# A change to a kernel

A Trainium2 kernel in raw Bass. Each change is traced through the code before it is run; then its result is given, and at the end why.

## The inputs

From the reference program:

~~~python
D_MODEL = 1024
BATCH = 1
SEQ = 256
DEPTH = 1
MLA_HEADS = 16
MLA_Q_RANK = 256
MLA_KV_RANK = 256
MLA_NOPE_DIM = 64
MLA_ROPE_DIM = 32
MLA_QK_DIM = MLA_NOPE_DIM + MLA_ROPE_DIM
MLA_V_DIM = D_MODEL // MLA_HEADS
ROPE_THETA = 10000.0
DIFF_HEADS = 8
DIFF_QK_DIM = 64
DIFF_V_DIM = D_MODEL // DIFF_HEADS
N_EXPERTS = 16
CAPACITY_FACTOR = 2
EXPERT_FF = 2 * D_MODEL
Q_BLOCK = 128
EPS = 1e-6
IN_COLS = (
    MLA_Q_RANK,
    MLA_KV_RANK,
    MLA_ROPE_DIM,
    DIFF_HEADS * 2 * DIFF_QK_DIM,
    DIFF_HEADS * 2 * DIFF_QK_DIM,
    DIFF_HEADS * DIFF_V_DIM,
    D_MODEL,
    D_MODEL,
)
IN_WIDTH = sum(IN_COLS)
HEAD_DIM = 64
CONV_HEADS = 4
ATTN_HEADS = 8
SGU_HEADS = 4
CONV_W = CONV_HEADS * HEAD_DIM
ATTN_W = ATTN_HEADS * HEAD_DIM
SGU_W = SGU_HEADS * HEAD_DIM
D_MIX = CONV_W + ATTN_W + SGU_W
D_IN_PROJ = 3 * CONV_W + 3 * ATTN_W + 2 * SGU_W
CONV_WIDTH = 3
CHUNK = 128
D_FF = 4 * D_MODEL
PLE_DIM = 256
_drawn_inputs = setup_inputs
def setup_inputs(seed=0):
    out = dict(first_inputs(seed))
    for name, value in second_inputs(seed + 1).items():
        if name != "x":
            out[name + "_2"] = value
    return out
def setup_inputs(seed=0):
    import zlib
    import numpy as np
    out = dict(_drawn_inputs(seed))
    spreads = {}
    factors = {'b_gate': 6.916,
     'mla_q_norm_w': 8.0,
     'mla_kv_norm_w': 8.0,
     'mla_q_hnorm_w': 8.0,
     'mla_k_hnorm_w': 8.0,
     'diff_q_hnorm_w': 3.999,
     'diff_k_hnorm_w': 4.744,
     'diff_lambda': 4.988,
     'diff_subln_w': 4.263,
     'ffn_norm_w': 3.595,
     'q_norm_g_2': 112.314,
     'k_norm_g_2': 200.0,
     'sgu_norm_g_2': 42.639,
     'sgu_b_2': 32.473,
     'norm3_g_2': 200.0,
     'norm2_g_2': 6.393,
     'p_2': 4.335,
     'w_ple_gate_2': 6.155,
     'w_ple_proj_2': 4.344}
    for name, (base, spread) in spreads.items():
        noise = np.random.default_rng([zlib.crc32(name.encode()), seed]).standard_normal(out[name].shape)
        drawn = base * np.exp(spread * noise) if base else spread * noise
        out[name] = __import__('jax').numpy.asarray(drawn.astype(out[name].dtype))
    for name, factor in factors.items():
        out[name] = (out[name] * factor).astype(out[name].dtype)
    return out
~~~

## The kernel

This version passes the check below. Parts that the changes do not touch are left out, as marked.

~~~python
from contextlib import ExitStack
import math
import concourse.bass as bass
import concourse.mybir as mybir
F32 = mybir.dt.float32
F32R = mybir.dt.float32r
I32 = mybir.dt.int32
ALU = mybir.AluOpType
ACT = mybir.ActivationFunctionType
AX = mybir.AxisListType.X
P = 128
T = 256
HALVES = T // P
# ... lines 14 to 24 left out
EXPERTS, CAP, FF = 16, 32, 2048
# ... lines 26 to 33 left out
OWN_SLOTS, SLOT = 8, 2048
# ... lines 35 to 42 left out
DENSE_SLOTS = 5
WBUFS = OWN_SLOTS - DENSE_SLOTS
DMA_SCRATCH = 1024
SBUF_BASE = DMA_SCRATCH + 128
# ... lines 47 to 65 left out
RSQRT_MAGIC = float(0x5F3759DF)
def hybrid_blocks(nc, t):
    ctx = ExitStack()
    with ctx:
        used = [SBUF_BASE]
        def sb(name, shape, dt=F32):
            v = nc.alloc_sbuf_tensor_at(name, shape, dt, offset=used[0]).ap()
            used[0] += (math.prod(shape[1:]) * 4 + 31) // 32 * 32
            return v
        def sem(name):
            return ctx.enter_context(nc.semaphore(name))
        spare_slot = sb("spare_slot", [P, WIDE])
        ring_at = used[0]
        ring = sb("ring", [P, OWN_SLOTS, SLOT])
        w_split = nc.alloc_sbuf_tensor_at("w_split", [P, WBUFS, 2, SLOT // 2], F32R,
                                          offset=ring_at + DENSE_SLOTS * SLOT * 4).ap()
        xs = sb("xs", [P, HALVES, D])
        xn = sb("xn", [P, HALVES, D])
        hT_at = used[0]
        hT_hi, hT_lo = sb("hT_hi", [P, KT, T], F32R), sb("hT_lo", [P, KT, T], F32R)
        hT_f = nc.alloc_sbuf_tensor_at("hT_f", [P, KT, T], F32, offset=hT_at).ap()
        hT_slot = nc.alloc_sbuf_tensor_at("hT_slot", [P, WIDE], F32, offset=hT_at).ap()
        ident = sb("ident", [P, P])
        ones = sb("ones", [P, P])
# ... lines 90 to 98 stand in the diff
        stat = sb("stat", [P, 640])
        arena_at = used[0]
        arena = sb("arena", [P, 25 * 1024])
        ps = ctx.enter_context(nc.psum_tensor("ps", [P, 8, 512], F32))
        psf = ps[:, :, :].rearrange("p b n -> p (b n)")
        def at(off, *shape):
            n = math.prod(shape)
            v = arena[:, off:off + n]
            names = "abcd"[:len(shape)]
            if len(shape) > 1:
                v = v.rearrange(f"p ({' '.join(names)}) -> p {' '.join(names)}", **dict(zip(names, shape)))
            return v
        def split_at(name, off, *shape):
            return nc.alloc_sbuf_tensor_at(name, [P, *shape], F32R, offset=arena_at + off * 4).ap()
        K = 1024
# ... lines 114 to 122 left out
        cT = [split_at(n, 18 * K + 1152 + i * K, 2, RT, T) for i, n in enumerate(("cT_hi", "cT_lo"))]
# ... lines 124 to 131 left out
        kr = at(24 * K + 832, HALVES, ROPE)
        posb = at(14 * K, 4, T)
        posi = at(15 * K, 3, T).bitcast(I32)
        EXPERT_RING = 2 * K
        hid_g = at(22 * K, FCOL)
        hid = at(22 * K + 512, FCOL)
        hidT = at(23 * K, 4, P)
        xe = at(23 * K + 512, KT, CAP)
        gated = at(23 * K + 768, HALVES, P)
        scat = at(24 * K, T)
        ye = at(24 * K + 256, DCOL)
        onehot = at(24 * K + 512, HALVES, CAP)
# ... lines 144 to 150 stand in the diff
        sgu_in = at(0, SG, P)
        p_in = at(512, HALVES, PLE)
        wsT = at(0, SG, P)
        pT = [split_at(n, 512 + i * 512, PLE // P, T) for i, n in enumerate(("pT_hi", "pT_lo"))]
        p_f = at(1536, PLE // P, T)
        yT = [split_at(n, (18 + i * 2) * K, KT, T) for i, n in enumerate(("yT_hi", "yT_lo"))]
        a_bT = at(4 * K, 2, T)
        a_hT = at(4 * K + 512, 2, T)
        root_row = at(6 * K, T)
        diag = at(6 * K + 256, T)
        conv = at(5 * K, 2, T + CONVW - 1)
        conv_y = at(5 * K + 520, T)
# ... lines 163 to 175 left out
        fT = [split_at(n, i * 8 * K, DFF // P, T) for i, n in enumerate(("fT_hi", "fT_lo"))]
# ... lines 177 to 186 left out
        sums = [stat[:, 88 + 4 * i:92 + 4 * i] for i in range(2)]
        rec = [stat[:, 96 + 4 * i:100 + 4 * i] for i in range(2)]
        lam, lam_s = stat[:, 104:105], stat[:, 106:108]
        qk_w, qk_w2 = stat[:, 126:127], stat[:, 125:126]
        freq = stat[:, 108:124]
        posc_f = stat[:, 128:136]
        nw = [stat[:, 440 + 64 * i:504 + 64 * i] for i in range(3)]
        ss_kr = stat[:, 232:234]
        ss_d, rstd_d = stat[:, 16:48], stat[:, 48:80]
        ss_o, rstd_o = stat[:, 272:288], stat[:, 288:304]
        rmax, rsum, rinv = stat[:, 304:306], stat[:, 306:308], stat[:, 308:310]
        rstd_0 = stat[:, 310:312]
# ... lines 199 to 205 stand in the diff
        chunk_used, tail_loaded = sem("chunk_used"), sem("tail_loaded")
        split_hi, split_lo, tile_used = sem("split_hi"), sem("split_lo"), sem("tile_used")
        x_loaded, norm_w_loaded = sem("x_loaded"), sem("norm_w_loaded")
        vec_loaded, small_loaded = sem("vec_loaded"), sem("small_loaded")
        late_loaded, pw_raw = sem("late_loaded"), sem("pw_raw")
        gate_bias_loaded = sem("gate_bias_loaded")
        masks_ready = sem("masks_ready")
        vec_done, vec_ready = sem("vec_done"), sem("vec_ready")
        ffn_vec_ready = sem("ffn_vec_ready")
        pw_done, pw_ready = sem("pw_done"), sem("pw_ready")
        tr_done, hi_ready, lo_ready = sem("tr_done"), sem("hi_ready"), sem("lo_ready")
        sq_act, rstd_ready = sem("sq_act"), sem("rstd_ready")
        xn_dve, xn_act, x_ready = sem("xn_dve"), sem("xn_act"), sem("x_ready")
        block_dve, block_act = sem("block_dve"), sem("block_act")
        sq_ready, sq_read = sem("sq_ready"), sem("sq_read")
        c_sq, c_norm = sem("c_sq"), sem("c_norm")
        cT_done, cT_hi, cT_lo = sem("cT_done"), sem("cT_hi"), sem("cT_lo")
        dqk_ready, qk_ready = sem("dqk_ready"), sem("qk_ready")
        lam_in, lam_exp = sem("lam_in"), sem("lam_exp")
        angle_ready, trig_ready = sem("angle_ready"), sem("trig_ready")
        gate_in, gate_ready = sem("gate_in"), sem("gate_ready")
        hT_done, hT_evac, hS_done, hS_read = sem("hT_done"), sem("hT_evac"), sem("hS_done"), sem("hS_read")
        max_ready, exp_done, prob_ready = sem("max_ready"), sem("exp_done"), sem("prob_ready")
        hP_done, hP_evac, hO_done, hO_evac = sem("hP_done"), sem("hP_evac"), sem("hO_done"), sem("hO_evac")
# ... lines 230 to 236 stand in the diff
        xe_ready, silu_done, hid_ready = sem("xe_ready"), sem("silu_done"), sem("hid_ready")
        hidT_done, hidT_ready, ye_ready = sem("hidT_done"), sem("hidT_ready"), sem("ye_ready")
        gated_ready, scat_done, scat_ready = sem("gated_ready"), sem("scat_done"), sem("scat_ready")
        bank_scattered, e_scatter, moe_added = sem("bank_scattered"), sem("e_scatter"), sem("moe_added")
        diag_ready, row_done, row_read, conv_read = sem("diag_ready"), sem("row_done"), sem("row_read"), sem("conv_read")
        gelu_done, v_ready = sem("gelu_done"), sem("v_ready")
        qk2_ready, qkT2_done, qkT2_evac = sem("qk2_ready"), sem("qkT2_done"), sem("qkT2_evac")
        z_done, left_ready, taken_ready = sem("z_done"), sem("left_ready"), sem("taken_ready")
        stick_cleared, left_read, w_ready = sem("stick_cleared"), sem("left_read"), sem("w_ready")
        wT_done, wT_ready, qk_w2_ready = sem("wT_done"), sem("wT_ready"), sem("qk_w2_ready")
        yb_done, y_conv, y_pair, y_gate = sem("yb_done"), sem("y_conv"), sem("y_pair"), sem("y_gate")
# ... lines 248 to 252 left out
        dve_step, act_step, pool_step = sem("dve_step"), sem("act_step"), sem("pool_step")
# ... lines 254 to 299 left out
        def dense_freed(slot):
            r = RING_TURN[slot // 2]
            last = EXPERTS * EXPERT_CHUNKS - 1
            return T1_RELEASES + last - (turn(last) - r) % TURNING + 1
        ALL_EXPERTS = T1_RELEASES + EXPERTS * EXPERT_CHUNKS
# ... lines 305 to 308 left out
        SET = {"A": 0, "B": 4, "C": 1}
        def pieces(name):
            cols = COLS[name]
            n = -(-cols // 512)
            width = cols // n if cols % 512 and cols % 512 < 256 else 512
            return [(c, min(width, cols - c)) for c in range(0, cols, width)]
        def pset(s, h, n=D):
            return psf[:, 512 * SET[s] + h * D:512 * SET[s] + h * D + n]
        def cut_up(name):
            return pieces(name)[0][1] < 512 < COLS[name]
        def two_pieces(src):
            return src.rearrange("p (j c) -> p j c", j=2)[:, :, 0:C_COLS // 2]
# ... lines 321 to 327 stand in the diff
        CORNERS = [(j, h) for j in range(2) for h in range(HALVES)]
        block = ctx.enter_context(nc.Block())
        @block.sync
        def _(sp):
            x_dram = t["x"][0].rearrange("(h p) d -> p h d", p=P)
            sp.dma_start(xs[:, :, :], x_dram).then_inc(x_loaded, 16)
            def load(i):
                slot = i % DENSE_SLOTS
                if i >= n_first and i - DENSE_SLOTS < n_first:
                    sp.wait_ge(chunk_used, dense_freed(slot))
                elif i >= DENSE_SLOTS:
                    sp.wait_ge(split_lo, 2 * (i - DENSE_SLOTS + 1))
# ... lines 340 to 397 left out
            with sp.Fori(1, EXPERTS // PAIR) as pair_i:
# ... lines 399 to 403 left out
            for i, (j, h) in enumerate(CORNERS):
# ... lines 405 to 416 left out
            return EVACS.index(name) + 1
        def half_complete(engine, name, h):
            if h == 0:
                engine.wait_ge(half_done, HALVES_APART.index(name) + 1)
            else:
                engine.wait_ge(tile_used, done(name))
        def corner_complete(engine, name, i):
            if i < len(CORNERS) - 1:
                engine.wait_ge(corner_done, list(CLOSED).index(name) * (len(CORNERS) - 1) + i + 1)
            else:
                engine.wait_ge(tile_used, done(name))
        def corner(name, i):
# ... lines 429 to 434 stand in the diff
            def step(ins):
                count[0] += 1
                ins.then_inc(pool_step, 1)
                pool.wait_ge(pool_step, count[0])
            def mask(buf, fill_in, fill_out, op, pattern, mult):
                step(pool.memset(buf[:, :], fill_in))
                pool.affine_select(out=buf[:, :], in_=buf[:, :], compare_op=op, fill=fill_out, base=0,
                                   pattern=pattern, channel_multiplier=mult).then_inc(masks_ready, 1)
            mask(ident, 0.0, 1.0, ALU.not_equal, [[-1, P]], 1)
            step(pool.memset(raw_mask, 0.0))
            step(pool.affine_select(out=raw_mask, in_=raw_mask, compare_op=ALU.is_gt, fill=-2.0 ** 126, base=1 - P,
                                    pattern=[[1, P]], channel_multiplier=1))
            step(pool.tensor_scalar(never[:, :], raw_mask, 1.0, None, ALU.mult))
            pool.tensor_scalar(ident_r[:, :], ident[:, :], 1.0, None, ALU.mult).then_inc(masks_ready, 1)
            pool.memset(ones[:, :], 1.0).then_inc(masks_ready, 1)
            pool.iota(slot_ids[:, :], pattern=[[1, CAP]], base=1, channel_multiplier=0, allow_small_or_imprecise_dtypes=True).then_inc(masks_ready, 1)
            for i in range(HR):
                f = pool.memset(freq[:, i:i + 1], INV_FREQ[i])
            f.then_inc(masks_ready, 1)
# ... lines 454 to 459 stand in the diff
                pool.tensor_tensor(xn[:, h, :], dq[:, h, :], dq[:, h, :], ALU.mult).then_inc(od_sums, 1)
            pool.wait_ge(od_root, 1)
            for h in range(HALVES):
                od = dq[:, h, :].rearrange("p (n d) -> p n d", d=DV)
                r = rstd_o[:, h * DHEADS:(h + 1) * DHEADS]
                step(pool.tensor_tensor(od, od, r.unsqueeze(2).to_broadcast([P, DHEADS, DV]), ALU.mult))
                step(pool.tensor_tensor(od, od, wl.unsqueeze(1).to_broadcast([P, DHEADS, DV]), ALU.mult))
            pool.sem_inc(od_ready, 1)
            pool.wait_ge(gate_ready, 3)
            cols = slice(D // 2, D)
            pool.tensor_tensor(dq[:, :, cols], dq[:, :, cols], gb[:, :, cols], ALU.mult).then_inc(od_gated, 1)
            pool.wait_ge(hP_done, DHEADS + HEADS)
            step(pool.memset(router_w, 0.0))
            step(pool.tensor_tensor(router_w[:, :, 0:EXPERTS], router[:, :, :],
                                    vec[:, VEC["ffn_norm_w"]:VEC["ffn_norm_w"] + KT].unsqueeze(2).to_broadcast([P, KT, EXPERTS]),
                                    ALU.mult))
            step(pool.tensor_tensor(group_sum, ident[:, 0:EXPERTS], ident[:, CAP:CAP + EXPERTS], ALU.add))
            step(pool.tensor_tensor(group_sum, group_sum, ident[:, 2 * CAP:2 * CAP + EXPERTS], ALU.add))
            pool.tensor_tensor(group_sum, group_sum, ident[:, 3 * CAP:3 * CAP + EXPERTS], ALU.add).then_inc(router_w_ready, 1)
            pool.wait_ge(gather_done, 1)
            pool.wait_ge(pw_raw, 3)
            step(pool.affine_select(out=wsT, in_=wsT, compare_op=ALU.is_ge, fill=0.0, base=0, pattern=[[0, SG], [1, P]],
                                    channel_multiplier=-1))
# ... lines 483 to 485 left out
            pool.wait_ge(moe_added, 4 * EXPERTS + 4)
# ... lines 487 to 492 left out
        def _(act):
# ... lines 494 to 503 left out
            def square_half():
                act.activation(xn[:, 0, :], xs[:, 0, :], ACT.Square, accum_out=ss_x[:, 0:1]).then_inc(sq_act, 1)
# ... lines 506 to 508 left out
            def high_stage(s, base, weight, kts=range(KT)):
                for kt in kts:
# ... lines 511 to 513 left out
                    act.activation(hT_hi[:, kt, :], ps[:, base + kt // 2, (kt % 2) * T:(kt % 2 + 1) * T], ACT.Copy,
# ... lines 515 to 533 left out
            act.activation(xn[:, 1, :], xs[:, 1, :], ACT.Square, accum_out=ss_x[:, 1:2])
# ... lines 535 to 541 left out
            for j in range(2):
                for h in range(HALVES):
                    act.activation(sq[:, (2 * j + h) * RANK:(2 * j + h + 1) * RANK], c_sb[:, h, j * RANK:(j + 1) * RANK], ACT.Square,
                                   accum_out=ss_c[:, 2 * j + h:2 * j + h + 1]).then_inc(c_sq, 1)
            for h in range(HALVES):
                act.activation(sq[:, D + h * ROPE:D + (h + 1) * ROPE], c_sb[:, h, 2 * RANK:C_COLS], ACT.Square,
                               accum_out=ss_kr[:, h:h + 1]).then_inc(c_sq, 1)
# ... lines 549 to 609 left out
            for i in range(DHEADS + 1):
# ... lines 611 to 626 left out
                if i >= 1:
                    u = i - 1
                    act.wait_ge(max_ready, u + 1)
                    for j in range(4):
                        e = act.activation(diff_scores[u % 3][:, j, :], diff_scores[u % 3][:, j, :], ACT.Exp,
                                           bias=mxn[u % 2][:, j:j + 1], accum_out=sums[u % 2][:, j:j + 1])
# ... lines 633 to 638 left out
            for i in range(HEADS + 1):
# ... lines 640 to 650 left out
                if i >= 1:
# ... lines 652 to 654 left out
                    for h in range(HALVES):
                        e = act.activation(scores[u % 2][:, h, :], ps[:, 5, h * T:(h + 1) * T], ACT.Exp,
                                           bias=mxn[u % 2][:, h:h + 1], scale=QK ** -0.5, accum_out=sums[u % 2][:, h:h + 1])
# ... lines 658 to 674 left out
            for i, (j, h) in enumerate(CORNERS):
                cols = slice(j * 512, (j + 1) * 512)
                act.wait_ge(x_ready, i + 1)
                square = act.activation(xn[:, h, cols], xs[:, h, cols], ACT.Square, accum_out=ss_corner[:, h, j:j + 1])
# ... lines 679 to 686 left out
            for h in range(HALVES):
                e = act.activation(logit[:, h, :], ps[:, 4, h * EXPERTS:(h + 1) * EXPERTS], ACT.Exp, bias=rmax[:, h:h + 1],
# ... lines 689 to 696 left out
            with act.Fori(0, EXPERTS // PAIR) as pair_i:
# ... lines 698 to 822 left out
            for i, (j, h) in enumerate(CORNERS):
# ... lines 824 to 827 left out
        def _(dve):
            count = [0]
            def step(ins):
                count[0] += 1
                ins.then_inc(dve_step, 1)
                dve.wait_ge(dve_step, count[0])
            def roots(ss, out, n, dim, ready=None, between=None):
                v, a, y = nw[0][:, 0:n], nw[1][:, 0:n], nw[2][:, 0:n]
                step(dve.tensor_scalar(v, ss, 1.0 / dim, EPS, ALU.mult, ALU.add))
                step(dve.tensor_scalar(a.bitcast(I32), v.bitcast(I32), 1, None, ALU.logical_shift_right))
                step(dve.tensor_scalar(y.bitcast(I32), a.bitcast(I32), -1.0, RSQRT_MAGIC, ALU.mult, ALU.add))
                step(dve.tensor_scalar(v, v, -0.5, None, ALU.mult))
                for k in range(3):
                    step(dve.tensor_tensor(a, y, y, ALU.mult))
                    step(dve.tensor_tensor(a, a, v, ALU.mult))
                    last = dve.scalar_tensor_tensor(out if k == 2 else y, a, 1.5, y, ALU.add, ALU.mult)
# ... lines 844 to 848 left out
            def square_half():
                step(dve.scalar_tensor_tensor(xn[:, 1, :], xs[:, 1, :], 1.0, xs[:, 1, :], ALU.mult, ALU.mult,
                                              accum_out=ss_x[:, 1:2]))
# ... lines 852 to 867 left out
            def low_stage(s, base, weight, kts=range(KT)):
                for kt in kts:
                    if kt % 2 == 0:
                        dve.wait_ge(hi_ready, KT * STAGES.index(s) + kt + 2)
                    src = ps[:, base + kt // 2, (kt % 2) * T:(kt % 2 + 1) * T]
# ... lines 873 to 889 left out
            dve.wait_ge(vec_done, 1)
# ... lines 891 to 901 left out
            dve.wait_ge(vec_done, 2)
# ... lines 903 to 920 left out
            for i, (op, c) in enumerate(((ALU.arith_shift_right, 12), (ALU.bitwise_and, 4095))):
# ... lines 922 to 933 left out
            def distances(h):
# ... lines 935 to 937 left out
                step(dve.scalar_tensor_tensor(posb[:, 2, :], posb[:, 2, :], 4096.0, posb[:, 3, :], ALU.mult, ALU.add))
# ... lines 939 to 947 left out
            step(dve.tensor_scalar(turns, ang, 1.0 / (2 * math.pi), ROUND, ALU.mult, ALU.add))
            step(dve.tensor_scalar(turns, turns, -ROUND, None, ALU.add))
            for c in TWO_PI_PARTS:
                step(dve.scalar_tensor_tensor(ang, turns, -c, ang, ALU.mult, ALU.add))
            step(dve.tensor_scalar(sin_a, ang, PI_BELOW, -PI_BELOW, ALU.min, ALU.max))
            step(dve.tensor_scalar(ang, ang, math.pi / 2, None, ALU.add))
            step(dve.tensor_scalar(tmp, ang, math.pi, -2 * math.pi, ALU.is_gt, ALU.mult))
            step(dve.tensor_tensor(ang, ang, tmp, ALU.add))
# ... lines 956 to 963 left out
            dve.tensor_reduce(lam_s, lam_t, AX, ALU.add).then_inc(lam_in, 1)
            step(dve.tensor_tensor(rows("mla_q_hnorm_w")[:, 0:NOPE], rows("mla_q_hnorm_w")[:, 0:NOPE],
                                   rows("mla_k_hnorm_w")[:, 0:NOPE], ALU.mult))
            def head_sums(n, src, out):
                dve.wait_ge(sq_ready, n + 1)
                dve.tensor_reduce(out, src, AX, ALU.add).then_inc(sq_read, 1)
# ... lines 970 to 972 left out
            def diff_scale(buf):
                v = buf.rearrange("p h (n d) -> p (h n) d", d=DQK)
                dve.tensor_tensor(v, v, rstd_d.unsqueeze(2).to_broadcast([P, 2 * HEADS, DQK]), ALU.mult).then_inc(dqk_ready, 1)
            def rotate(x1, x2, cos, sin, t1, t2, third=None):
# ... lines 977 to 982 left out
                if third in (None, 2):
                    step(dve.tensor_tensor(x2, x2, cos, ALU.mult))
                    step(dve.tensor_tensor(x2, x2, t1, ALU.add))
            def rope(third):
                q4 = q.rearrange("p h (n d) -> p h n d", d=QK)
                full = [P, HALVES, HEADS, HR]
                rotate(q4[:, :, :, NOPE:NOPE + HR], q4[:, :, :, NOPE + HR:QK], cos_t.unsqueeze(2).to_broadcast(full),
                       sin_t.unsqueeze(2).to_broadcast(full), *rope_t, third=third)
# ... lines 991 to 1011 left out
            step(dve.tensor_scalar(lam, lam_s[:, 0:1], LAM_INIT, lam_s[:, 1:2], ALU.add, ALU.subtract))
            dve.wait_ge(trig_ready, 1)
            sin_t, cos_t = (trig[:, i, :].rearrange("p (h i) -> p h i", h=HALVES) for i in (4, 5))
            step(dve.tensor_tensor(kr, c_sb[:, :, 2 * RANK:C_COLS],
                                   rows("mla_k_hnorm_w")[:, NOPE:QK].unsqueeze(1).to_broadcast([P, HALVES, ROPE]), ALU.mult))
# ... lines 1017 to 1028 left out
            step(dve.tensor_tensor(ss_k.rearrange("p (h n) -> p h n", h=HALVES), ss_k.rearrange("p (h n) -> p h n", h=HALVES),
                                   ss_kr.unsqueeze(2).to_broadcast([P, HALVES, HEADS]), ALU.add))
# ... lines 1031 to 1042 left out
            step(dve.tensor_tensor(qh, qh, rstd_q.unsqueeze(2).to_broadcast([P, n_heads, QK]), ALU.mult))
            low_parts("dv", 5, 7)
            step(dve.tensor_tensor(qh, qh, rows("mla_q_hnorm_w").unsqueeze(1).to_broadcast([P, n_heads, QK]), ALU.mult))
# ... lines 1046 to 1048 left out
            def gate_bias(name, g, h):
                dve.wait_ge(tile_used, done(name))
                dve.scalar_tensor_tensor(g[:, h, :], pset(SETS[name], h), rstd_0[:, h:h + 1], bgate,
                                         ALU.mult, ALU.add).then_inc(gate_in, 1)
            for i in range(1, DHEADS + 2):
                if i - 1 < DHEADS:
# ... lines 1055 to 1059 left out
                    for m in range(2):
                        dve.scalar_tensor_tensor(s[:, 2 * m:2 * m + 2, :].rearrange("p h k -> p (h k)"),
                                                 dist.rearrange("p h k -> p (h k)"), -2.0 ** (-8.0 * (u + 1) / DHEADS),
                                                 ps[:, 5 + m, :], ALU.mult, ALU.add).then_inc(hS_read, 1)
# ... lines 1064 to 1085 left out
                if i == 5 or i == 6:
                    kh = kf[:, i - 5, :].rearrange("p (n d) -> p n d", d=QK)[:, :, 0:NOPE]
                    r = rstd_k[:, (i - 5) * HEADS:(i - 4) * HEADS]
                    dve.tensor_tensor(kh, kh, r.unsqueeze(2).to_broadcast([P, HEADS, NOPE]), ALU.mult).then_inc(qk_ready, 1)
                if i == 7:
                    wide = [P, HALVES, HEADS, ROPE]
                    dve.tensor_tensor(kf.rearrange("p h (n d) -> p h n d", d=QK)[:, :, :, NOPE:QK],
                                      kr.unsqueeze(2).to_broadcast(wide),
                                      rstd_k.rearrange("p (h n) -> p h n", h=HALVES).unsqueeze(3).to_broadcast(wide),
# ... lines 1095 to 1103 left out
            for i in range(1, HEADS + 3):
# ... lines 1105 to 1141 left out
                if i == 6:
                    dve.wait_ge(od_sums, HALVES)
                    step(dve.tensor_reduce(ss_o, sq.rearrange("p (n d) -> p n d", d=DV), AX, ALU.add))
                if i == 7:
                    roots(ss_o, rstd_o, 2 * DHEADS, DV, od_root)
            for i in range(2):
# ... lines 1148 to 1151 left out
                dve.tensor_tensor(ga[:, :, c], ga[:, :, c], dq[:, :, c], ALU.add).then_inc(merged_ready, 1)
            low_stage("merge", 0, None)
            low_parts("out", 3)
            def add_product(name):
                for h in range(HALVES):
                    half_complete(dve, name, h)
                    dve.tensor_tensor(xs[:, h, :], pset(SETS[name], h), xs[:, h, :], ALU.add).then_inc(x_ready, 1)
            def add_corner(name, i):
                j, h = CORNERS[i]
                x = xs[:, h, j * 512:(j + 1) * 512]
                corner_complete(dve, name, i)
                dve.tensor_tensor(x, corner(name, i), x, ALU.add).then_inc(x_ready, 1)
            for i in range(3):
                add_corner("out", i)
            for b in (0, 1):
                dve.wait_ge(tr_done, 4 * TRANSPOSED.index("ffn") + b + 1)
                dve.tensor_copy(hT_f[:, 2 * b:2 * b + 2, :], ps[:, b, :].rearrange("p (k t) -> p k t", k=2)).then_inc(router_dve, 1)
            add_corner("out", 3)
            dve.wait_ge(sq_act, 2)
# ... lines 1171 to 1183 stand in the diff
            for h in range(HALVES):
                dve.tensor_scalar(aff[:, h, :], logit[:, h, :], rinv[:, h:h + 1], None, ALU.mult).then_inc(aff_ready, 1)
            dve.wait_ge(affT_done, 1)
            r0 = ps[0:EXPERTS, 5, 0:T]
            src = r0
            for k in range(CAP // 8):
                step(dve.max(top8[:, k, :], src))
                if k + 1 < CAP // 8:
# ... lines 1192 to 1207 stand in the diff
            with dve.Fori(0, EXPERTS // PAIR) as pair_i:
                for j_e in range(PAIR):
                    e = pair_i * PAIR + j_e
                    for h in range(HALVES):
                        dve.tensor_scalar(onehot[:, h, :], slot_ids[:, :], slot_t[:, h, bass.ds(e, 1)], None,
                                          ALU.is_equal).then_inc(onehot_ready, 1)
                    dve.wait_ge(scat_done, e + 1)
                    for h in range(HALVES):
                        dve.tensor_scalar(gated[:, h, :].rearrange("p (j s) -> p j s", s=CAP),
                                          slot_ids[:, :].unsqueeze(1).to_broadcast([P, P // CAP, CAP]), slot_t[:, h, bass.ds(e, 1)], aff[:, h, bass.ds(e, 1)],
                                          ALU.is_equal, ALU.mult).then_inc(gated_ready, 1)
                    dve.wait_ge(gather_done, e + 1)
                    w = ffn_vec[:, :].unsqueeze(2).to_broadcast([P, KT, CAP])
                    dve.tensor_tensor(xe, ps[:, 1, 0:KT * CAP].rearrange("p (k s) -> p k s", k=KT), w, ALU.mult).then_inc(xe_ready, 1)
# ... lines 1222 to 1225 left out
                    for j in range(4):
# ... lines 1227 to 1231 left out
                        dve.tensor_tensor(xv, ps[:, 4 + j, :].rearrange("p (h d) -> p h d", h=HALVES), xv, ALU.add
# ... lines 1233 to 1239 left out
            dve.wait_ge(moe_added, 4 * EXPERTS + 4)
# ... lines 1241 to 1244 left out
            for h in range(HALVES):
                dve.tensor_scalar(diag[:, h * P:(h + 1) * P], ident[:, :], rstd_x[:, h:h + 1], None, ALU.mult).then_inc(diag_ready, 1)
# ... lines 1247 to 1252 left out
            def scaled_qk(h):
                n = slice(2 * SHEADS * h, 2 * SHEADS * (h + 1))
                dve.tensor_tensor(qk2[:, h, :].rearrange("p (n d) -> p n d", d=SHD),
                                  pset(SETS["qk2"], h).rearrange("p (n d) -> p n d", d=SHD),
                                  rstd_d[:, n].unsqueeze(2).to_broadcast([P, 2 * SHEADS, SHD]), ALU.mult).then_inc(qk2_ready, 1)
# ... lines 1258 to 1283 left out
            def gating_scale():
                roots(ss_d[:, 0:2 * SG], rstd_d[:, 0:2 * SG], 2 * SG, SGU // SG)
                v = cv2.rearrange("p h (n d) -> p (h n) d", d=SGU // SG)
                step(dve.tensor_tensor(v, v, rstd_d[:, 0:2 * SG].unsqueeze(2).to_broadcast([P, 2 * SG, SGU // SG]), ALU.mult))
                dve.tensor_tensor(cv2, cv2, rows("sgu_norm_g_2").unsqueeze(1).to_broadcast([P, HALVES, SGU]),
                                  ALU.mult).then_inc(cv_ready, 1)
            def gated_unit():
                dve.wait_ge(sv_done, 1)
                for g in range(SG):
# ... lines 1293 to 1295 left out
                    dve.scalar_tensor_tensor(yc[:, :, g * w:(g + 1) * w], s, b, u2[:, :, g * w:(g + 1) * w], ALU.add,
# ... lines 1297 to 1300 left out
            r2 = root_row.unsqueeze(1).to_broadcast([P, 2, T])
# ... lines 1302 to 1310 left out
            def convolution(ct):
# ... lines 1312 to 1315 left out
                for j in range(1, CONVW):
                    step(dve.scalar_tensor_tensor(conv_y, conv[:, ct, j:j + T], w[j], conv_y, ALU.mult, ALU.add))
                step(dve.tensor_tensor(conv_y, conv_y, a_bT[:, ct, :], ALU.mult))
                split_y(conv_y.unsqueeze(1), MIXED_AT["conv"][ct], y_conv)
            def stick_weights(p):
                dve.wait_ge(left_ready, p + 1)
                dve.tensor_tensor_scan(stick, left[p % 2], whole_stick, 0.0, ALU.mult, ALU.add).then_inc(left_read, 1)
# ... lines 1323 to 1328 left out
            def split_pair(p):
                dve.wait_ge(yb_done, p + 1)
                split_y(ps[:, 3, 0:T].unsqueeze(1), MIXED_AT["pair"][p], y_pair)
# ... lines 1332 to 1390 left out
            def add_down(i):
# ... lines 1392 to 1394 left out
                dve.scalar_tensor_tensor(x, corner("down", i), rstd_2[:, h:h + 1], x, ALU.mult, ALU.add).then_inc(x_ready, 1)
# ... lines 1396 to 1409 left out
            for i, (j, h) in enumerate(CORNERS):
# ... lines 1411 to 1413 left out
                dve.tensor_tensor(gate2[:, h, cols], xs[:, h, cols], gate2[:, h, cols], ALU.add).then_inc(out_ready, 1)
        @block.tensor
        def _(pe):
# ... lines 1417 to 1421 left out
            def transpose_bank(src, base, b, halves):
                for h in halves:
                    for kt in (2 * b, 2 * b + 1):
                        m = pe.transpose(ps[:, base + b, (kt % 2) * T + h * P:(kt % 2) * T + (h + 1) * P],
                                         src[:, h, kt * P:(kt + 1) * P], ident[:, :])
                return m
            def transposes(s, src, base, ready=None):
                for h in range(HALVES):
                    if ready is not None:
                        ready(h)
                    for b in range(4):
                        m = transpose_bank(src, base, b, [h])
# ... lines 1434 to 1437 left out
            def tiles(name, left, kts=None, piece=None, ready=None):
                parts = list(enumerate(pieces(name)))
# ... lines 1440 to 1473 left out
            def opening(name, left, ready, bank_free):
# ... lines 1475 to 1478 left out
                for i, (j, h) in enumerate(CORNERS):
# ... lines 1480 to 1488 left out
            def closing(name, left, ready=None, between=None):
                first_kt = TILES[name] - CLOSED[name]
                for i, (j, h) in enumerate(CORNERS):
# ... lines 1492 to 1512 left out
            def tiles_T(name, kts=None, ready=None):
                for kt in kts if kts is not None else range(TILES[name]):
# ... lines 1515 to 1519 left out
                    def pass_T(ct, part_w, left, start, stop):
                        return pe.matmul(ps[:, SET[SETS[name]] + ct // 2, (ct % 2) * T:(ct % 2 + 1) * T],
                                         w[:, part_w, ct * P:(ct + 1) * P], left[:, kt, :], start=start, stop=stop,
                                         skip_group_check=True)
# ... lines 1524 to 1532 left out
            def keep_clock(bank, n):
                for _ in range(n):
                    pe.matmul(ps[:, bank, 0:P], ident[:, :], ident[:, :], start=True, stop=True)
# ... lines 1536 to 1539 left out
            keep_clock(7, WARM_START)
# ... lines 1541 to 1543 left out
            pe.transpose(ps[:, 4, 0:KT], vec_rows[0:KT, :], ident[0:KT, 0:KT]).then_inc(vec_done, 1)
# ... lines 1545 to 1547 left out
            for r in range(IN_ROWS):
                pe.transpose(ps[:, 0, NVEC + r * IN_CHUNKS:NVEC + (r + 1) * IN_CHUNKS], ffn_rows[:, r::IN_ROWS],
                             ident[0:IN_CHUNKS, 0:IN_CHUNKS])
            pe.transpose(ps[:, 0, 0:NVEC], vec_rows[:, :], ident[0:NVEC, 0:NVEC]).then_inc(vec_done, 1)
# ... lines 1552 to 1556 left out
            for j in range(2):
                for kt in range(RT):
                    for h in range(HALVES):
                        c0 = j * RANK + kt * P
                        m = pe.transpose(ps[:, 4 + j, kt * T + h * P:kt * T + (h + 1) * P], c_sb[:, h, c0:c0 + P], ident[:, :])
# ... lines 1562 to 1575 left out
            def diff_probs(u):
# ... lines 1577 to 1579 left out
                for kb in range(2):
                    for h in range(HALVES):
                        m = pe.transpose(ps[:, 7, kb * T + h * P:kb * T + (h + 1) * P],
                                         diff_scores[u % 3][:, h, kb * P:(kb + 1) * P], ident[:, :])
# ... lines 1584 to 1594 left out
            def diff_transposes(u):
# ... lines 1596 to 1599 left out
                for j, buf in enumerate((dq, dk)):
                    for h in range(HALVES):
                        m = pe.transpose(ps[:, 4, j * T + h * P:j * T + (h + 1) * P], buf[:, h, u * P:(u + 1) * P], ident[:, :])
# ... lines 1603 to 1629 left out
            for i in range(HEADS + 3):
                if i < HEADS:
# ... lines 1632 to 1635 left out
                    for j, buf in enumerate((q, kf)):
                        for h in range(HALVES):
                            m = pe.transpose(ps[0:QK, 4, j * T + h * P:j * T + (h + 1) * P], buf[:, h, i * QK:(i + 1) * QK], ident[:, :])
# ... lines 1639 to 1655 left out
                if 0 <= i - 2 < HEADS:
# ... lines 1657 to 1659 left out
                    for kb in range(2):
                        for h in range(HALVES):
                            m = pe.transpose(ps[:, 6, kb * T + h * P:kb * T + (h + 1) * P], scores[u % 2][:, h, kb * P:(kb + 1) * P], ident[:, :])
# ... lines 1663 to 1678 left out
            keep_clock(3, WARM_MERGE)
            for kt in range(KT):
                pe.wait_ge(merged_ready, 1 if kt < KT // 2 else 2)
                for h in range(HALVES):
                    m = pe.transpose(ps[:, kt // 2, (kt % 2) * T + h * P:(kt % 2) * T + (h + 1) * P],
                                     ga[:, h, kt * P:(kt + 1) * P], ident[:, :])
# ... lines 1685 to 1693 left out
            def router_parts(kts):
                for kt in kts:
                    j = kt % (P // CAP)
                    m = pe.matmul(ps[j * CAP:(j + 1) * CAP, 5, 0:T], router_w[:, kt, :], hT_f[:, kt, :],
                                  start=kt < P // CAP, stop=kt >= KT - P // CAP, skip_group_check=True)
# ... lines 1699 to 1718 left out
            for h in range(HALVES):
                m = pe.matmul(ps[:, 4, h * EXPERTS:(h + 1) * EXPERTS], parts[:, h * P:(h + 1) * P], group_sum,
                              start=True, stop=True)
            m.then_inc(logit_done, 1)
            keep_clock(7, WARM_SOFTMAX)
            pe.wait_ge(aff_ready, 2)
            for h in range(HALVES):
                m = pe.transpose(ps[0:EXPERTS, 5, h * P:(h + 1) * P], aff[:, h, :], ident[:, :])
            m.then_inc(affT_done, 1)
            pe.wait_ge(late_loaded, 32)
            for g in range(SG):
                m = pe.transpose(ps[:, 0, g * P:(g + 1) * P], sgu_in[:, g, :], ident[:, :])
            m.then_inc(pw_done, 1)
            for kt in range(PLE // P):
                for h in range(HALVES):
# ... lines 1734 to 1743 stand in the diff
            pe.wait_ge(pw_raw, 3)
            for s in (scat_done, hidT_done, e_scatter):
                pe.sem_inc(s, 1)
            def expert(e, last, weights):
                pe.wait_ge(onehot_ready, 2 * e + 2)
                pe.wait_ge(hid_ready, e + 1)
                for kt in range(KT):
                    for h in range(HALVES):
                        m = pe.matmul(ps[:, 1, kt * CAP:(kt + 1) * CAP], xn[:, h, kt * P:(kt + 1) * P], onehot[:, h, :],
                                      start=h == 0, stop=h == HALVES - 1)
                m.then_inc(gather_done, 1)
                pe.wait_ge(gated_ready, 2 * e + 2)
                pe.wait_ge(ye_ready, e + 1)
                for h in range(HALVES):
                    m = pe.transpose(ps[:, 3, 256 + h * P:256 + (h + 1) * P], gated[:, h, :], ident[:, :])
                m.then_inc(scat_done, 1)
                pe.wait_ge(xe_ready, e + 1)
                for bank in range(2):
                    for c in range(IN_CHUNKS):
                        w = weights(bank * IN_CHUNKS + c)
                        w = w.rearrange("p (r f) -> p r f", r=IN_ROWS)
                        for r in range(IN_ROWS):
                            kt = c * IN_ROWS + r
                            for j in range(4):
                                m = pe.matmul(ps[j * CAP:(j + 1) * CAP, bank, :], xe[:, kt, :], w[:, r, j * FCOL:(j + 1) * FCOL],
                                              start=kt == 0, stop=kt == KT - 1, skip_group_check=True)
                        m.then_inc(chunk_used, 1)
                pe.wait_ge(hid_ready, e + 2)
                for r in range(OUT_ROWS):
                    m = pe.transpose(ps[:, 2, r * P:(r + 1) * P], hid[:, r::OUT_ROWS], ident[:, :])
# ... lines 1774 to 1776 left out
                for c in range(OUT_CHUNKS):
                    if last and c >= OUT_CHUNKS - 2:
                        keep_clock(0, WARM_LAST)
                    w = weights(2 * IN_CHUNKS + c)
                    w = w.rearrange("p (r d) -> p r d", r=OUT_ROWS)
                    for r in range(OUT_ROWS):
                        if c == OUT_CHUNKS - 1 and r == OUT_ROWS - 1:
                            pe.wait_ge(tail_loaded, 16 * (e + 1))
                        for j in range(4):
                            m = pe.matmul(ps[j * CAP:(j + 1) * CAP, 3, 0:DCOL], hidT[:, r, c * CAP:(c + 1) * CAP],
                                          w[:, r, j * DCOL:(j + 1) * DCOL], start=c == 0 and r == 0,
                                          stop=c == OUT_CHUNKS - 1 and r == OUT_ROWS - 1, skip_group_check=True)
# ... lines 1789 to 1791 left out
                for j in range(4):
                    for h in range(HALVES):
                        m = pe.matmul(ps[:, 4 + j, h * DCOL:(h + 1) * DCOL], scat[j * CAP:(j + 1) * CAP, h * P:(h + 1) * P],
                                      ye[j * CAP:(j + 1) * CAP, :], start=True, stop=True)
# ... lines 1796 to 1804 left out
            with pe.Fori(1, EXPERTS // PAIR) as pair_i:
# ... lines 1806 to 1812 left out
            keep_clock(0, WARM_MIX)
            for b in range(4):
                pe.wait_ge(moe_added, 4 * EXPERTS + b + 1)
# ... lines 1816 to 1819 left out
            pe.matmul(ps[:, 3, 0:T], ones[:, :], diag, start=True, stop=True).then_inc(row_done, 1)
# ... lines 1821 to 1824 left out
            for j in range(SATT // P):
                for i in range(2):
                    for h in range(HALVES):
                        m = pe.transpose(ps[:, 4 + j, i * T + h * P:i * T + (h + 1) * P],
                                         qk2[:, h, i * SATT + j * P:i * SATT + (j + 1) * P], ident[:, :])
# ... lines 1830 to 1838 left out
            def pair_turned(p):
                pe.wait_ge(w_ready, p + 1)
                pe.wait_ge(wT_ready, p)
                for m in range(2):
                    for b, to in ((0, 0), (2, P), (1, T)):
                        o = TURNED + SC * m + to
                        last = pe.transpose(psf[:, o:o + P], parted[:, SC * m + b * P:SC * m + (b + 1) * P], ident[:, :])
                last.then_inc(wT_done, 1)
            def pair_output(p):
                pe.wait_ge(wT_ready, p + 1)
                pe.wait_ge(y_pair, p)
                for m in range(2):
# ... lines 1851 to 1853 left out
                    pe.matmul(ps[r, 3, 0:T], v2[:, 0, u * SHD:(u + 1) * SHD], w[:, 0:T], start=True, stop=False,
                              skip_group_check=True)
                    last = pe.matmul(ps[r, 3, P:T], v2[:, 1, u * SHD:(u + 1) * SHD], w[:, T:SC], start=False, stop=True,
                                     skip_group_check=True)
# ... lines 1858 to 1896 left out
            for kt in range(SGU // P):
                for h in range(HALVES):
                    m = pe.transpose(ps[:, 0, kt * T + h * P:kt * T + (h + 1) * P], yc[:, h, kt * P:(kt + 1) * P], ident[:, :])
# ... lines 1900 to 1943 left out
~~~

## The check

Each version is built for the chip and then run in the instruction-level simulator with its race detector on. The run must end, and the outputs must be finite and agree with the reference within bounds. A version can fail by a data race, a semaphore race, a deadlock, NaN or inf, wrong values, a read of memory that it has not written, or a refusal by the build. The simulator fills memory that was never written with NaN and refuses most reads of bytes that still belong to an earlier tile.

## Change 1, to the kernel above

~~~diff
--- before.py
+++ after.py
@@ -90,9 +90,15 @@
         never = sb("never", [P, P], F32R)
         ident_r = sb("ident_r", [P, P], F32R)
         slot_ids = sb("slot_ids", [P, CAP])
+        rows_at = used[0]
         vec_rows = sb("vec_rows", [NVEC, P])
+        upto_f = nc.alloc_sbuf_tensor_at("upto_f", [P, P], F32, offset=rows_at).ap()
+        upto = nc.alloc_sbuf_tensor_at("upto", [P, P], F32R, offset=rows_at).ap()
         vec = sb("vec", [P, NVEC])
+        rows_at = used[0]
         ffn_rows = sb("ffn_rows", [IN_CHUNKS, P * IN_ROWS])
+        ones_r = nc.alloc_sbuf_tensor_at("ones_r", [P, P], F32R, offset=rows_at).ap()
+        picked = nc.alloc_sbuf_tensor_at("picked", [P, 2, HALVES, EXPERTS], F32R, offset=rows_at + P * 4).ap()
         ffn_vec = sb("ffn_vec", [P, KT])
         row = sb("row", [P, NROW])
         router = sb("router", [P, KT, EXPERTS])
@@ -144,7 +150,8 @@
         logit = at(24 * K + 576, HALVES, EXPERTS)
         aff = at(24 * K + 608, HALVES, EXPERTS)
         slot_t = at(24 * K + 640, HALVES, EXPERTS)
-        routing = at(22 * K, 5, T)[0:EXPERTS]
+        ranked = at(24 * K + 672, 2, HALVES, EXPERTS)
+        routing = at(22 * K, 2, T)[0:EXPERTS]
         router_w = at(23 * K + 512, KT, CAP)
         parts = at(24 * K, T)
         group_sum = at(24 * K + 896, EXPERTS)
@@ -199,7 +206,6 @@
         rstd_2 = stat[:, 632:634]
         posc = sb("posc", [P, HALVES, 3], I32)
         top8 = sb("top8", [EXPERTS, 4, 8])
-        rcount = sb("rcount", [EXPERTS, 2])
         dense_loaded = [sem(f"dense_loaded{i}") for i in range(DENSE_SLOTS)]
         slot_loaded = [sem(f"slot_loaded{i}") for i in range(TURNING)]
         spare_loaded, last_arena_loaded, hT_loaded = sem("spare_loaded"), sem("last_arena_loaded"), sem("hT_loaded")
@@ -230,7 +236,9 @@
         od_sums, od_root, od_ready = sem("od_sums"), sem("od_root"), sem("od_ready")
         od_gated, merged_ready = sem("od_gated"), sem("merged_ready")
         logit_done, rmax_ready, rexp_done, aff_ready = sem("logit_done"), sem("rmax_ready"), sem("rexp_done"), sem("aff_ready")
-        affT_done, slot_done, slotT_done, onehot_ready = sem("affT_done"), sem("slot_done"), sem("slotT_done"), sem("onehot_ready")
+        affT_done, onehot_ready = sem("affT_done"), sem("onehot_ready")
+        least_ready, least_done = sem("least_ready"), sem("least_done")
+        count_ready, picked_ready, ranks_done = sem("count_ready"), sem("picked_ready"), sem("ranks_done")
         gather_done = sem("gather_done")
         router_act, router_dve, router_w_ready = sem("router_act"), sem("router_dve"), sem("router_w_ready")
         parts_done, parts_read = sem("parts_done"), sem("parts_read")
@@ -321,7 +329,7 @@
         N_VEC = len(VEC_ROWS) - 1 + len(HALF_ROWS) + 1
         SPARE_AFTER = 20
         WARM_START, WARM_MERGE = 9, 6
-        WARM_SOFTMAX, WARM_CHOICE, WARM_GATHER = 4, 24, 2
+        WARM_SOFTMAX, WARM_CHOICE, WARM_LEAST, WARM_GATHER = 4, 13, 2, 4
         WARM_LAST, WARM_MIX = 4, 2
         TURNED = 6 * 512
         MIXED_AT = {"pair": (0, 1, 4, 5), "conv": (2, 3)}
@@ -429,6 +437,7 @@
             j, h = CORNERS[i]
             return pset(SETS[name], h)[:, j * 512:(j + 1) * 512]
         raw_mask = hid[:, 0:P]
+        ranks = ps[:, 7, 256:320].rearrange("p (k h e) -> p k h e", k=2, h=HALVES)
         @block.gpsimd
         def _(pool):
             count = [0]
@@ -454,6 +463,12 @@
             wl = row[:, ROW["diff_subln_w"]:ROW["diff_subln_w"] + DV]
             pool.wait_ge(small_loaded, 16 * N_SMALL)
             step(pool.tensor_scalar(wl, wl, 1.0 - LAM_INIT, None, ALU.mult))
+            pool.wait_ge(vec_done, 2)
+            step(pool.memset(upto_f, 1.0))
+            step(pool.affine_select(out=upto_f, in_=upto_f, compare_op=ALU.is_ge, fill=0.0, base=0, pattern=[[1, P]],
+                                    channel_multiplier=-1))
+            pool.tensor_scalar(upto, upto_f, 1.0, None, ALU.mult).then_inc(count_ready, 1)
+            pool.tensor_scalar(ones_r, ones[:, :], 1.0, None, ALU.mult).then_inc(count_ready, 1)
             pool.wait_ge(hO_evac, DHEADS)
             pool.wait_ge(sq_read, 5)
             for h in range(HALVES):
@@ -1171,13 +1186,12 @@
             step(dve.tensor_tensor(ss_x, ss_corner[:, :, 0], ss_corner[:, :, 1], ALU.add))
             roots(ss_x, rstd_x, 2, D, rstd_ready)
             dve.wait_ge(rstd_ready, 2)
-            work, sel, eq, cum, zero = (routing[:, i, :] for i in range(5))
+            work, least_row = routing[:, 0, :], routing[:, 1, 0:P]
             dve.wait_ge(logit_done, 1)
             lp = ps[:, 4, 0:HALVES * EXPERTS].rearrange("p (h e) -> p h e", h=HALVES)
             step(dve.tensor_reduce(rmax, lp, AX, ALU.max))
             dve.scalar_tensor_tensor(rmax, rmax, -1.0, rstd_x, ALU.mult, ALU.mult).then_inc(rmax_ready, 1)
             dve.tensor_scalar(by_rows(xn[:, 1, :]), by_chunks(xs[:, 1, :]), rstd_x[:, 1:2], None, ALU.mult).then_inc(xn_dve, 1)
-            step(dve.memset(zero, 0.0))
             dve.wait_ge(rexp_done, 1)
             step(dve.tensor_reduce(rsum, logit, AX, ALU.add))
             step(dve.reciprocal(rinv, rsum))
@@ -1192,16 +1206,15 @@
                     step(dve.match_replace(work, top8[:, k, :], src, -1.0))
                     src = work
             least = top8[:, CAP // 8 - 1, 7:8]
-            step(dve.tensor_scalar(sel, r0, least, None, ALU.is_gt, ALU.add, accum_out=rcount[:, 0:1]))
-            step(dve.tensor_scalar(rcount[:, 1:2], rcount[:, 0:1], -1.0, float(CAP), ALU.mult, ALU.add))
-            step(dve.tensor_scalar(eq, r0, least, None, ALU.is_equal))
-            step(dve.tensor_tensor_scan(cum, eq, zero, 0.0, ALU.add, ALU.add))
-            step(dve.scalar_tensor_tensor(eq, cum, rcount[:, 1:2], eq, ALU.is_le, ALU.mult))
-            step(dve.tensor_tensor(sel, sel, eq, ALU.add))
-            step(dve.tensor_tensor_scan(cum, sel, zero, 0.0, ALU.add, ALU.add))
-            dve.tensor_tensor(cum, cum, sel, ALU.mult).then_inc(slot_done, 1)
-            dve.wait_ge(slotT_done, 1)
-            step(dve.tensor_copy(slot_t, ps[:, 6, 0:HALVES * EXPERTS].rearrange("p (h e) -> p h e", h=HALVES)))
+            dve.tensor_copy(least_row, least.to_broadcast([EXPERTS, P])).then_inc(least_ready, 1)
+            dve.wait_ge(least_done, 1)
+            bound = ps[:, 6, 0:EXPERTS].unsqueeze(1).to_broadcast([P, HALVES, EXPERTS])
+            for k, op in enumerate((ALU.is_gt, ALU.is_equal)):
+                dve.tensor_tensor(picked[:, k], aff, bound, op).then_inc(picked_ready, 1)
+            dve.wait_ge(picked_ready, 2)
+            dve.wait_ge(ranks_done, 1)
+            step(dve.tensor_tensor(ranked, ranks, picked[:, :, :, :].bitcast(F32), ALU.mult))
+            step(dve.tensor_tensor(slot_t, ranked[:, 0], ranked[:, 1], ALU.add))
             dve.sem_inc(hid_ready, 1)
             dve.sem_inc(moe_added, 4)
             dve.wait_ge(ffn_vec_ready, 1)
@@ -1734,10 +1747,17 @@
                     m = pe.transpose(ps[:, 1, kt * T + h * P:kt * T + (h + 1) * P], p_in[:, h, kt * P:(kt + 1) * P], ident[:, :])
             m.then_inc(pw_done, 1)
             keep_clock(7, WARM_CHOICE)
-            pe.wait_ge(slot_done, 1)
+            pe.wait_ge(least_ready, 1)
+            pe.transpose(ps[:, 6, 0:EXPERTS], routing[:, 1, 0:P], ident[0:EXPERTS, 0:EXPERTS]).then_inc(least_done, 1)
+            keep_clock(7, WARM_LEAST)
+            pe.wait_ge(count_ready, 2)
+            pe.wait_ge(picked_ready, 2)
+            pe.matmul(ranks, upto, picked[:, :, :, :], start=True, stop=False, skip_group_check=True)
+            pe.matmul(ranks[:, :, 1, :], ones_r, picked[:, :, 0, :], start=False, stop=False, skip_group_check=True)
             for h in range(HALVES):
-                m = pe.transpose(ps[:, 6, h * EXPERTS:(h + 1) * EXPERTS], routing[:, 3, h * P:(h + 1) * P], ident[0:EXPERTS, 0:EXPERTS])
-            m.then_inc(slotT_done, 1)
+                m = pe.matmul(ranks[:, 1], ones_r, picked[:, 0, h].unsqueeze(1).to_broadcast([P, HALVES, EXPERTS]),
+                              start=False, stop=h == HALVES - 1, skip_group_check=True)
+            m.then_inc(ranks_done, 1)
             keep_clock(7, WARM_GATHER)
             pe.wait_ge(xn_act, 1)
             pe.wait_ge(xn_dve, 1)
~~~

### Trace

1. The hunks in diff order.
 - Aliases: `upto_f` and `upto` lie over `vec_rows`. `ones_r` and `picked` lie over `ffn_rows`, `picked` at +512 bytes.
 - Arena: `ranked` at 24K+672, and `routing` shrinks from 5 to 2 rows.
 - `rcount` is removed.
 - Semaphores: `slot_done` and `slotT_done` go. `least_ready`, `least_done`, `count_ready`, `picked_ready` and `ranks_done` come.
 - Constants: WARM_CHOICE 24 to 13, WARM_LEAST 2 is new, WARM_GATHER 2 to 4.
 - `ranks` is PSUM bank 7, columns 256:320.
 - Pool builds the triangle and the ones.
 - DVE drops the memset of `zero`, and replaces the scans by a threshold, two comparisons and two combining ops.
 - PE gains a transpose into bank 6 and four matmuls into bank 7.

2. Do the aliases fit? `upto` takes 128 x 4 = 512 bytes per partition, and `vec_rows` reserves 512. `ones_r` takes 512, and `picked` 2 x 2 x 16 x 4 = 256, ending at 768. `hT_slot [P, WIDE]` covers hT_hi and hT_lo, 4096 floats. A chunk of that width over the 2048 columns indexed by `j * FCOL` gives IN_ROWS = 2, if the left-out chunk constants agree, so `ffn_rows` is 256 x 4 = 1024 bytes. The aliases then stay inside it.

3. Who last reads the old rows? PE transposes `vec_rows[0:KT]` (vec_done 1), then `ffn_rows`, then `vec_rows[:, :]` with vec_done 2. Pool does `pool.wait_ge(vec_done, 2)` before its memset. The Trainium skill's TensorE page says matmuls complete in program order, so value 2 covers every printed transpose of both buffers. The DMA loads precede those transposes. For Pool's writes, closed by that wait.

4. Pool operands. The memset is stepped and the select is stepped, so `upto` reads finished bytes. The select keeps 1 where m - k >= 0, so `upto[k, m]` is 1 for k <= m. `ones` was written earlier by Pool, and several `step` waits stand between. Each core also reads only its own partitions. `count_ready` reaches 2, and PE waits for 2. All are SBUF operands, so GpSimd touches no PSUM.

5. Arena. `slot_t` ends at 24K+672, `ranked` runs to 24K+736, `kr` starts at 24K+832 and `group_sum` at 24K+896. `routing` is 22K to 22K+512, and `hid` starts there. No printed name live in this phase meets `ranked`.

6. Threshold path. `least` is `top8[:, 3, 7:8]`, written by a stepped `dve.max`. The copy writes `least_row` [16, 128] and raises `least_ready` to 1. PE waits, transposes it to `ps[:, 6, 0:16]` and raises `least_done`. A pass-through fp32 transpose keeps the bits, so equality against `aff` still holds. `aff` was written by DVE without a step, but `affT_done` follows PE's `aff_ready` 2, which DVE has waited for. Each comparison has one PSUM input (`bound`) and one SBUF input. `work` and `least_row` are different rows. Closed.

7. Semaphore counts: `picked_ready` is raised by both comparisons, k = 0 and 1. PE waits for 2 before the matmuls and DVE waits for 2 itself. `ranks_done` rises once, on the last matmul. There is no cycle: DVE waits on `least_done`, PE on `least_ready`, then PE on `picked_ready`, then DVE on `ranks_done`.

8. Arithmetic by hand. Matmul 1 with start=True gives inclusive counts inside each half for k = 0 and 1. Matmul 2 adds half 0's totals to half 1 for both k. The last two add the totals of `picked[:, 0, h]` for h = 0 and 1 to both halves of k = 1. An above-threshold token gets its rank, and a tied one gets count(greater) plus its tie rank. Ranks past 32 match no entry of `slot_ids`, 1 to 32. The later matmuls lack start, but their columns had the bits set by matmul 1. Values are sound, and 0, 1 and small sums suit F32R.

9. Does a filler matmul spoil the accumulation? `keep_clock(7, WARM_LEAST)` precedes matmul 1 and none stands between the four. The filler after them clears only bits, and writes columns 0:128, so the data at 256:320 survives by address.

10. Who uses bank 7 while DVE reads `ranks`? PE issues, in order:
 `m.then_inc(ranks_done, 1)`
 `keep_clock(7, WARM_GATHER)`
 `pe.wait_ge(xn_act, 1)`
 The filler is `pe.matmul(ps[:, bank, 0:P], ident, ident, start=True, stop=True)`, four times, with no wait before it. At `ranks_done` = 1 DVE leaves its wait and runs `dve.tensor_tensor(ranked, ranks, picked..., ALU.mult)`, reading bank 7 columns 256:320 on all 128 partitions. PE writes bank 7 columns 0:128 on the same partitions in that same window.

11. Is anything ordering the pair? PE's next waits, `xn_act` and `xn_dve`, come after the filler, and neither is raised by the `ranked` op. DVE waits only for `ranks_done`, which the filler does not raise. The columns are disjoint, but the Trainium skill's PSUM page says that two engines on one bank and quadrant at once collide even at disjoint columns, and that guarding goes by bank. The old code kept the roles apart: DVE read bank 6 there while the filler wrote bank 7. The kernel elsewhere respects this too, as with `dve.wait_ge(hi_ready, ... + kt + 2)` before both engines' halves of one bank.

12. Other bank pairs. During `keep_clock(7, WARM_LEAST)` DVE reads bank 6 as `bound`, a different bank. The transpose into bank 6 comes after `least_ready`, when DVE reads bank 5 no more. The earlier filler (WARM_CHOICE) writes bank 7 while DVE reads bank 5. These are clean.

13. Forecast. Values, counts and space hold in the printed lines. The one fault is the filler on bank 7 against DVE's read of `ranks`. Both are released at the same moment by the same matmul, so the overlap is met on practically every schedule, and it would be reported as a PSUM bank conflict. The residual doubt is whether the detector judges by bank or by bytes.

Verdict before the run: it fails with a data race (chance of passing: 23 in 100).

### Result

The version failed with a data race.

~~~text
PsumBankConflict: PSUM bank conflict (core 0): DVE READ(ps) and the earlier PE WRITE(ps) both use PSUM bank 7, partitions 0-31, and nothing orders them: the earlier instruction is PE instruction #1243 and engine DVE is only synchronized with PE instructions through #1239.
Prior Instruction I-5032 :  PE Matmult out=[dt.float32@ps_set+3584:[[4096, 128], [1, 128]]] in=[dt.float32@ident_58_set:[[128, 128], [1, 128]], dt.float32@ident_58_set:[[128, 128], [1, 128]]] start_tensor_calc=True stop_tensor_calc=True tile_size=(128, 128) tile_position=(0, 0) 
Current Instruction I-2597 : DVE TensorTensor wait:S[ranks_done]>=1 out=[dt.float32@arena_74_set+25248:[[25600, 128], [1, 64]]] in=[dt.float32@ps_set+3840:[[4096, 128], [1, 64]], dt.float32@picked_69_set:[[64, 128], [1, 64]]] op=AluOpType.mult  update:S[dve_step]++1
~~~

## Trying a fix

Steps 10 and 11 found it. PE #1243 matches the last of four WARM_GATHER fillers, #1239 the matmul raising `ranks_done`; I-2597 reads `ranks`. The filler needs a bank whose readers are finished: bank 6, since both `bound` reads precede PE's passed `picked_ready` wait.

~~~diff
--- before.py
+++ after.py
@@ -1759,5 +1759,5 @@
                               start=False, stop=h == HALVES - 1, skip_group_check=True)
             m.then_inc(ranks_done, 1)
-            keep_clock(7, WARM_GATHER)
+            keep_clock(6, WARM_GATHER)
             pe.wait_ge(xn_act, 1)
             pe.wait_ge(xn_dve, 1)
~~~

The filler leaves bank 7, and its writes to bank 6 follow both comparisons through `picked_ready` 2. The threshold there is no longer needed. The next printed writes to bank 7 are expert scatters, behind `onehot_ready` and so behind the stepped `ranked` read. No count or space changes. The remaining risk is a left-out reader of bank 6, or a later fault in left-out lines that reuse the aliased rows; both look small. Chance of passing: 88 in 100.

The patched version passed the check.

The run confirms that the fillers in bank 7 were the fault, and it showed no second one; the patched version was not run on a chip. The patch cures the fault: the fillers write bank 6 only after `picked_ready` 2, when both `bound` reads are done. It adds no wait and gives up no part of the change. Moving `ranks` out of bank 7 would be another place to mend.

## Why change 1 failed

The rule that decides the case goes by bank and partitions, not by columns: the message judges so, and the Trainium skill's PSUM page says that semaphores should guard PSUM by bank and quadrant.

On a chip the read would be at risk if the accesses overlap, which is likely because the fillers follow at once: that page states that such an overlap raises `PSUM_COLLISION` and mostly returns wrong data to the reader. Not run on a chip. Before the change DVE read bank 6 there, so the fillers in bank 7 were harmless.

The trace in hindsight. Steps 10 and 11 decided it, and the message confirms the pair, the bank and the missing order. Step 13 is false in "Both are released at the same moment by the same matmul": only DVE waits on `ranks_done`, and the fillers wait on nothing and follow in PE order. Step 2 rests on a guess, since `WIDE`, `IN_CHUNKS` and `IN_ROWS` are left out; only with `IN_ROWS` = 2 does `ffn_rows` have 1024 bytes over the 768 used. The result settles step 13's open doubt: the detector judges by bank, not by bytes. The arithmetic of step 8 is backed by the patched version, which changes only the bank that the WARM_GATHER fillers write.

To carry over. When a change moves a matmul result that DVE or ACT reads into another PSUM bank, list the PE instructions issued after the increment that releases the reader, clock-keeping fillers included, and check that each one that writes that bank in the 32-partition quadrants being read, even at disjoint columns, is ordered after the read by a wait.
